# A change to a kernel

A Trainium2 kernel in raw Bass for eight cores. Each change is traced through the code before it is run; then its result is given, and at the end why.

## The inputs

From the reference program:

~~~python
D_MODEL = 4096
BATCH = 4
SEQ = 2048
DEPTH = 1
SGU_WIDTH = D_MODEL
SGU_GROUPS = 16
SGU_GROUP_DIM = SGU_WIDTH // SGU_GROUPS
CHUNK = 128
DIFF_HEADS = 16
DIFF_HEAD_DIM = D_MODEL // (2 * DIFF_HEADS)
DIFF_V_DIM = 2 * DIFF_HEAD_DIM
DIFF_QK_WIDTH = DIFF_HEADS * 2 * DIFF_HEAD_DIM
DIFF_WIDTH = DIFF_HEADS * DIFF_V_DIM
Q_BLOCK = 128
D_FF = 11008
CONV_WIDTH = 3
EPS = 1e-6
NEG_INF = -1e30
IN_SPLITS = (SGU_WIDTH, SGU_WIDTH, DIFF_QK_WIDTH, DIFF_QK_WIDTH, DIFF_WIDTH, SGU_WIDTH, DIFF_WIDTH)
IN_WIDTH = sum(IN_SPLITS)
kernel_name = "hybrid_sgu_diffattn_convffn_adaln"
def setup_inputs(seed: int = 0) -> dict:
    key = jax.random.key(seed)
    ks = jax.random.split(key, 24)
    L, D, F = DEPTH, D_MODEL, D_FF
    nrm = lambda k, shape, s: jax.random.normal(k, shape, jnp.float32) * s
    return {
        "x": nrm(ks[0], (BATCH, SEQ, D), 1.0),
        "c": nrm(ks[1], (BATCH, D), 1.0),
        "w_ada": nrm(ks[2], (L, D, 6 * D), 0.5 * D ** -0.5),
        "b_ada": nrm(ks[3], (L, 6 * D), 0.02),
        "norm1_g": 1.0 + nrm(ks[4], (L, D), 0.02),
        "norm2_g": 1.0 + nrm(ks[5], (L, D), 0.02),
        "w_in": nrm(ks[6], (L, D, IN_WIDTH), D ** -0.5),
        "sgu_norm_g": 1.0 + nrm(ks[7], (L, SGU_WIDTH), 0.02),
        "w_spatial": nrm(ks[8], (L, SGU_GROUPS, CHUNK, CHUNK), CHUNK ** -0.5),
        "b_spatial": 1.0 + nrm(ks[9], (L, SGU_GROUPS, CHUNK), 0.02),
        "q_norm_g": 1.0 + nrm(ks[10], (L, DIFF_HEAD_DIM), 0.02),
        "k_norm_g": 1.0 + nrm(ks[11], (L, DIFF_HEAD_DIM), 0.02),
        "lambda_q1": nrm(ks[12], (L, DIFF_HEAD_DIM), 0.1),
        "lambda_k1": nrm(ks[13], (L, DIFF_HEAD_DIM), 0.1),
        "lambda_q2": nrm(ks[14], (L, DIFF_HEAD_DIM), 0.1),
        "lambda_k2": nrm(ks[15], (L, DIFF_HEAD_DIM), 0.1),
        "subln_g": 1.0 + nrm(ks[16], (L, DIFF_V_DIM), 0.02),
        "w_out": nrm(ks[17], (L, D, D), D ** -0.5),
        "w_ff_up": nrm(ks[18], (L, D, 2 * F), D ** -0.5),
        "conv_w": nrm(ks[19], (L, CONV_WIDTH, 2 * F), CONV_WIDTH ** -0.5),
        "conv_b": nrm(ks[20], (L, 2 * F), 0.02),
        "w_ff_down": nrm(ks[21], (L, F, D), F ** -0.5),
    }
~~~

## The kernel

This version passes the check below. Parts that the changes do not touch are left out, as marked.

~~~python
# ... lines 1 to 4 stand in the diff
import concourse.mybir as mybir
from concourse.bass_utils import run_bass_kernel_spmd
F32 = mybir.dt.float32
BF16 = mybir.dt.bfloat16
I32 = mybir.dt.int32
AF = mybir.ActivationFunctionType
ALU = mybir.AluOpType
AX = mybir.AxisListType
EPS = 1e-6
# ... lines 14 to 18 left out
def even_tiles(n, mx):
    k = -(-n // mx)
    out, t = [], 0
    for i in range(k):
        w = n // k + (1 if i < n % k else 0)
        out.append((t, w))
        t += w
    return out
class Cfg:
    def __init__(self, D=4096, H=16, S=2048, F=11008, B=4, CUT=1128):
        self.D, self.H, self.S, self.F, self.B, self.CUT = D, H, S, F, B, CUT
        self.FC, self.FFC = D // 128, F // 128
        self.BASE = CUT // 128 * 128
        assert D == 256 * H and CUT % 2 == 0 and CUT > self.BASE
# ... lines 33 to 37 left out
        for name, w in [("ali", self.NALI), ("subg", 256), ("cT", self.FC), ("bada", 6 * self.FC), ("n1g", self.FC), ("n2g", self.FC),
                        ("sgug", self.FC), ("qg", 1), ("kg", 1), ("lam", 4), ("eps", 1),
                        ("convw", 3 * 2 * self.FFC), ("convb", 2 * self.FFC)]:
            o[name] = (n, w)
            n += w
        self.coff, self.NCST = o, n
class Role:
    def __init__(self, c, half):
# ... lines 46 to 58 left out
        for b in range(self.nlb):
            s, e = max(b * 128, self.qo), min(b * 128 + 128, self.lt)
            self.qblocks.append((self.lb0 + b, s - b * 128, e - s, s - self.qo))
# ... lines 62 to 70 left out
class SemPool:
    def __init__(self, nc, stack):
        self.nc, self.stack, self.h = nc, stack, []
    def get(self, i):
        while len(self.h) <= i:
            self.h.append(self.stack.enter_context(self.nc.semaphore(f"s{len(self.h)}")))
        return self.h[i]
class Buf:
    __slots__ = ("name", "last_w", "readers", "over")
    def __init__(self, name, over=()):
        self.name, self.last_w, self.readers, self.over = name, None, {}, list(over)
class Op:
    __slots__ = ("eng", "fns", "deps", "sem", "val", "needs_sig", "is_dma", "idx")
class Prog:
# ... lines 85 to 94 left out
    def op(self, eng, fns, reads=(), writes=(), dsem=None, deps=(), acc=False):
        if callable(fns):
            fns = [fns]
        o = Op()
        o.eng, o.fns, o.is_dma = eng, fns, dsem is not None
        o.sem = o.val = None
        o.needs_sig = False
        o.idx = self.nops
        self.nops += 1
        dd = {id(d): d for d in deps if d is not None}
        for b in reads:
            if b.last_w is not None:
                dd[id(b.last_w)] = b.last_w
        for b in writes:
            for ob in b.over:
                if ob.last_w is not None:
                    dd[id(ob.last_w)] = ob.last_w
                for r in ob.readers.values():
                    dd[id(r)] = r
            b.over = []
            if b.last_w is not None and not (acc and b.last_w.eng == eng and not b.last_w.is_dma):
                dd[id(b.last_w)] = b.last_w
            for r in b.readers.values():
                dd[id(r)] = r
        o.deps = list(dd.values())
        for d in o.deps:
            d.needs_sig = True
        key = ("dma", o.idx) if o.is_dma else eng
        for b in reads:
            b.readers[key] = o
        for b in writes:
            b.last_w = o
            b.readers = {}
        if o.is_dma:
            o.sem = dsem
            dsem.count += 16 * len(fns)
            o.val = dsem.count
            o.needs_sig = True
        self.q[eng].append(o)
        return o
# ... lines 135 to 169 left out
class Arena:
    def __init__(self, ap, lo, hi):
        self.ap, self.top, self.hi = ap, lo, hi
    def alloc(self, shape, dt):
        n = 1
        for s in shape[1:]:
            n *= s
        words = n if dt != BF16 else (n + 1) // 2
        off = self.top
        self.top += words
        assert self.top <= self.hi, f"arena overflow {self.top} > {self.hi}"
        v = self.ap[:, off:off + words]
        if dt != F32:
            v = v.bitcast(dt)[:, 0:n]
        if len(shape) == 3:
            v = v.rearrange("p (a b) -> p a b", a=shape[1])
        elif len(shape) == 4:
            v = v.rearrange("p (a b c) -> p a b c", a=shape[1], b=shape[2])
        return v
class Ring:
    def __init__(self, P, A, name, n, shape, dt, dma=False, over=(), views=None):
# ... lines 191 to 198 left out
class Front:
    def __init__(self, X, dst, Bd, src, tiles, A, nx):
        c, P = X.c, X.P
        self.X, self.dst, self.Bd, self.src, self.tiles, self.FC = X, dst, Bd, src, tiles, c.FC
# ... lines 203 to 206 left out
        self.acc = A.alloc([128, n], F32)
# ... lines 208 to 223 left out
    def raw(self, ti, fc):
        X, P = self.X, self.X.P
# ... lines 226 to 230 left out
        av = self.acc[:, a:a + w]
        if fc == 0:
            P.op("act", lambda e: e.activation(out=av, in_=xv, func=AF.Square), reads=[xb], writes=[self.Bacc[ti]])
        else:
# ... lines 235 to 237 left out
            P.op("dve", lambda e: e.tensor_tensor(out=av, in0=av, in1=qv, op=ALU.add), reads=[self.sq.b[q]], writes=[self.Bacc[ti]])
        if fc == self.FC - 1:
            X.later(3000, lambda: self.roots(ti), [("rs", ti)])
    def roots(self, ti):
        X, P = self.X, self.X.P
        assert X.cur == LNEXP
        a, w = self.tiles[ti]
        D = X.c.D
        bk = X.bank()
        blocks = [(b, min(128, a + w - b)) for b in range(a, a + w, 128)]
        for i, (b, m) in enumerate(blocks):
            self.token_sum(ti, b, m, self.X.ps[0:m, bk * 512 + 2 * i:bk * 512 + 2 * i + 2], bk)
        full = [x for x in blocks if x[1] == 128]
        for bs in ([full] if full else []) + [[x] for x in blocks if x[1] < 128]:
            i, m = blocks.index(bs[0]), bs[0][1]
            src = X.ps[0:m, bk * 512 + 2 * i:bk * 512 + 2 * (i + len(bs))].rearrange("p (a b) -> p a b", b=2)[:, :, 0:1]
            self.invert(src, self.rsT[0:m, bs[0][0] // 128:bs[0][0] // 128 + len(bs)].rearrange("p (a b) -> p a b", b=1), m, bk, self.BrsT[ti])
        bk2 = X.bank()
        o = X.ps[:, bk2 * 512:bk2 * 512 + w]
        P.op("pe", lambda e: e.matmul(o, lhsT=X.ones_f, rhs=self.acc[:, a:a + w], start=True, stop=True), reads=[self.Bacc[ti], X.Bones], writes=[X.Bps[bk2]])
        self.invert(o, self.rsb[:, a:a + w], 128, bk2, self.Brsb[ti])
    def token_sum(self, ti, b, m, o, bk):
        X = self.X
        X.P.op("pe", lambda e: e.matmul(o, lhsT=self.acc[:, b:b + m], rhs=X.ones_f[:, 0:2], start=True, stop=True), reads=[self.Bacc[ti], X.Bones], writes=[X.Bps[bk]], acc=True)
    def invert(self, src, dst, m, bk, B):
        X, P = self.X, self.X.P
        P.op("act", lambda e: e.activation(out=dst, in_=src, func=AF.Ln, bias=X.cc("eps")[0:m, :], scale=1.0 / X.c.D), reads=[X.Bps[bk], X.Bcst], writes=[B])
# ... lines 265 to 269 left out
    def final(self, ti, fc):
        X, P = self.X, self.X.P
# ... lines 272 to 275 left out
        P.op("dve", lambda e: e.scalar_tensor_tensor(out=xv, in0=xv, scalar=X.s1c[:, fc:fc + 1], in1=self.rsb[:, a:a + w], op0=ALU.mult, op1=ALU.mult),
             reads=[self.Brsb[ti], X.Bs1], writes=[xb])
        P.op("act", lambda e: e.activation(out=self.dst[:, fc, a:a + w], in_=xv, func=AF.Identity, bias=X.modT[:, fc:fc + 1], scale=1.0),
             reads=[xb, X.Bmod[0]], writes=[self.Bd[ti]], acc=True)
# ... lines 280 to 283 left out
class Ctx:
    def __init__(self, c, r, P, T, arena, AW, ps):
        self.c, self.r, self.P, self.T, self.arena, self.AW, self.ps = c, r, P, T, arena, AW, ps
        self.Bps = [Buf(f"ps{i}") for i in range(8)]
        self.clk = 0.0
        self.delayed = []
        self.pend = set()
        self.bg = None
        self.bg_every = 1e9
        self.bg_last = 0.0
# ... lines 294 to 299 stand in the diff
        while True:
            due = [d for d in self.delayed if d[0] <= self.clk]
            if not due:
                break
            d = min(due, key=lambda x: (x[0], x[1]))
            self.delayed.remove(d)
            self.done(d)
# ... lines 307 to 312 stand in the diff
        except StopIteration:
            self.bg = None
    def bg_set(self, gen, every):
        self.bg_drain()
        self.bg, self.bg_every, self.bg_last = gen, every, self.clk
    def bg_drain(self):
        while self.bg is not None:
            self.bg_step()
            self.clk_idle(300)
# ... lines 322 to 325 left out
    def later(self, ns, fn, keys):
        self.pend |= set(keys)
        self.delayed.append((self.clk + ns, len(self.delayed) + self.P.nops * 1000, fn, frozenset(keys)))
    def done(self, d):
        d[2]()
        for k in d[3]:
            if k[0] == "ps":
# ... lines 333 to 339 left out
    def force(self, key):
        while key in self.pend:
            d = min(self.delayed, key=lambda x: (x[0], x[1]))
            self.delayed.remove(d)
            self.done(d)
    def take(self, ring):
        k = ring.next()
        self.force((id(ring), k))
        return k
    def flush(self):
        self.bg_drain()
        while self.delayed:
            self.clk = max(self.clk, min(d[0] for d in self.delayed))
            self.tick(0)
    def bank(self):
        free = [k for k in range(self.nbank) if k not in self.busy]
        ks = [k for k in free if ("ps", k) not in self.pend]
        if not ks:
            self.force(("ps", min(free, key=lambda x: self.bank_use[x])))
            return self.bank()
        k = min(ks, key=lambda x: self.bank_use[x])
        self.bank_use[k] = self.bank_i
        self.bank_i += 1
        return k
    def mm(self, bk, out, pairs, reads, ncols, sub=4):
        n = len(pairs)
        self.busy.add(bk)
        for s in range(0, n, sub):
            fns = [(lambda e, l=l, rr=rr, i=i: e.matmul(out, lhsT=l, rhs=rr, start=(i == 0), stop=(i == n - 1)))
                   for i, (l, rr) in list(enumerate(pairs))[s:s + sub]]
            self.P.op("pe", fns, reads=reads, writes=[self.Bps[bk]], acc=True)
# ... lines 371 to 373 left out
    def cc(self, name, i=0, w=1):
        o, _ = self.c.coff[name]
        return self.cst[:, o + i:o + i + w]
    def setup(self):
        c, r, P, T = self.c, self.r, self.P, self.T
        FC = c.FC
        AW = self.AW
        small = Arena(self.arena, 0, AW)
        self.modT = small.alloc([128, 6 * FC], F32); self.Bmod = [Buf(f"mod{i}") for i in range(6)]
        self.s1c = small.alloc([128, FC], F32); self.s2c = small.alloc([128, FC], F32)
        self.Bs1, self.Bs2 = Buf("s1"), Buf("s2")
# ... lines 385 to 391 stand in the diff
        self.WR0 = self.MID - WRW
        self.R2 = self.SMALL
        self.R1 = self.R2 + max(FC * r.lt // 2, 12288)
        mid = Arena(self.arena, self.MID, AW)
        self.cst = mid.alloc([128, c.NCST], F32); self.Bcst = Buf("cst")
        self.ones_f = mid.alloc([128, 128], F32); self.ones_b = mid.alloc([128, 128], BF16); self.Bones = Buf("ones")
        self.ident = mid.alloc([128, 128], BF16); self.tri = mid.alloc([128, 128], BF16); self.Bid = Buf("id")
        self.scb = mid.alloc([128, FC], BF16); self.Bsc = Buf("scb")
# ... lines 400 to 405 stand in the diff
                    lambda e: e.dma_start(out=self.tri, in_=T["msk"][:, 1, :])], writes=[self.Bid], dsem=idt)
        P.op("dve", lambda e: e.memset(self.ones_f, 1.0), writes=[self.Bones])
        P.op("dve", lambda e: e.memset(self.ones_b, 1.0), writes=[self.Bones])
# ... lines 409 to 414 stand in the diff
        P.op("pe", lambda e: e.matmul(self.ps[:, 0:2], lhsT=self.ones_f, rhs=self.lp, start=True, stop=True),
             reads=[self.Blam, self.Bones], writes=[self.Bps[0]])
        P.op("act", lambda e: e.activation(out=self.le, in_=self.ps[:, 0:2], func=AF.Exp), reads=[self.Bps[0]], writes=[self.Blam])
        P.op("dve", lambda e: e.tensor_tensor(out=self.lt_, in0=self.le[:, 1:2], in1=self.le[:, 0:1], op=ALU.subtract),
             reads=[self.Blam], writes=[self.Blam])
        P.op("dve", lambda e: e.tensor_scalar_add(out=self.neglam, in0=self.lt_, scalar1=-LAMBDA_INIT), reads=[self.Blam], writes=[self.Blam])
        P.op("dve", lambda e: e.tensor_scalar_add(out=self.omlam, in0=self.neglam, scalar1=1.0), reads=[self.Blam], writes=[self.Blam])
        P.op("dve", lambda e: e.tensor_scalar_mul(out=self.cc("subg", 0, 256), in0=self.cc("subg", 0, 256), scalar1=1.0 - LAMBDA_INIT),
             reads=[self.Bcst], writes=[self.Bcst])
        self.wr = Ring(P, None, "w", 3, None, BF16, dma=True,
                       views=[Arena(self.arena, self.WR0 + k * self.SW, self.MID).alloc([128, FC, 256], BF16) for k in range(3)])
# ... lines 426 to 429 left out
    def tab(self, name):
        if self.cur != name:
            self.force("norm")
            self.cur = name
            self.P.op("act", lambda e: e.preload_act_table_set(name))
    def w_issue(self, now):
        P = self.P
        while self.issued < len(self.stream):
            i = self.issued
# ... lines 439 to 444 stand in the diff
            self.issued += 1
    def w_run(self, units):
        self.stream = units
        self.slot_of, self.before = [], []
        used = [-1] * len(self.wr.v)
        for i, u in enumerate(units):
            k = min(range(u[2]) if isinstance(u[2], int) else u[2], key=lambda x: used[x])
            self.slot_of.append(k)
            self.before.append(used[k])
            used[k] = i + (u[5] if len(u) > 5 else 0)
        for i, u in enumerate(units):
            self.w_issue(i)
            if u[3] is not None:
                u[3]()
            u[1](self.wr.v[self.slot_of[i]], self.wr.b[self.slot_of[i]])
    def together(self, units, run):
        held = []
        def member(i, u):
            def consume(wv, wb):
                held.append((wv, wb))
                if i == len(units) - 1:
                    run(held)
            return (u[0], consume, u[2], u[3], u[4], len(units) - 1 - i)
        return [member(i, u) for i, u in enumerate(units)]
    def ada_unit(self, part, p):
        c, P = self.c, self.P
        FC = c.FC
        gi = part * (c.D // 256) + p
        def consume(wv, wb):
            bk = self.bank()
            o = self.ps[:, bk * 512:bk * 512 + 2]
            for l in range(2):
                self.mm(bk, o[:, l:l + 1], [(wv[:, kc, l * 128:(l + 1) * 128], self.scb[:, kc:kc + 1]) for kc in range(FC)],
                        [wb, self.Bsc], 1, sub=FC)
            j = part * FC + 2 * p
            P.op("dve", lambda e: e.tensor_tensor(out=self.modT[:, j:j + 2], in0=o, in1=self.cc("bada", j, 2), op=ALU.add),
                 reads=[self.Bps[bk], self.Bcst], writes=[self.Bmod[part]], acc=True)
            if part in (1, 4):
                dst, g, Bd = (self.s1c, "n1g", self.Bs1) if part == 1 else (self.s2c, "n2g", self.Bs2)
                P.op("dve", lambda e: e.scalar_tensor_tensor(out=dst[:, 2 * p:2 * p + 2], in0=self.modT[:, j:j + 2], scalar=1.0,
# ... lines 485 to 490 stand in the diff
        tw_max = max(w for _, w in tiles)
        rings = [Ring(P, Ax, f"xin{i}", min(24, (Ax.hi - Ax.top) // tw_max), [128, tw_max], F32, dma=True, over=ov)
                 for i, (Ax, ov) in enumerate([(AX1, over1), (AX2, over2)])]
        sq = Ring(P, A, "sq", 2, [128, tw_max], F32, over=over)
        acc = A.alloc([128, tw_max], F32); Bacc = Buf("acc", over)
        rs = [A.alloc([128, w], F32) for _, w in tiles]
        Brs = [Buf(f"rs{i}", over) for i in range(len(tiles))]
        def load(xin, ti, fc):
# ... lines 499 to 503 left out
        def one(ti, fc, xv, xb):
            w = tiles[ti][1]
            q = sq.next()
            tgt, Bt = (acc[:, 0:w], Bacc) if fc == 0 else (sq.v[q][:, 0:w], sq.b[q])
            P.op("act", lambda e: e.activation(out=tgt, in_=xv, func=AF.Square), reads=[xb], writes=[Bt])
            if fc:
                P.op("dve", lambda e: e.tensor_tensor(out=acc[:, 0:w], in0=acc[:, 0:w], in1=tgt, op=ALU.add), reads=[Bt], writes=[Bacc])
            if fc == FC - 1:
                bk = self.bank()
                o = self.ps[:, bk * 512:bk * 512 + w]
                P.op("pe", lambda e: e.matmul(o, lhsT=self.ones_f, rhs=acc[:, 0:w], start=True, stop=True),
                     reads=[Bacc, self.Bones], writes=[self.Bps[bk]])
                P.op("act", lambda e: e.activation(out=rs[ti], in_=o, func=AF.Ln, bias=self.cc("eps"), scale=1.0 / D),
                     reads=[self.Bps[bk], self.Bcst], writes=[Brs[ti]])
                P.op("act", lambda e: e.activation(out=rs[ti], in_=rs[ti], func=AF.Exp, scale=-0.5), writes=[Brs[ti]])
        def two(ti, fc, xv, xb):
            a, w = tiles[ti]
            P.op("dve", lambda e: e.scalar_tensor_tensor(out=xv, in0=xv, scalar=self.s1c[:, fc:fc + 1], in1=rs[ti],
                                                         op0=ALU.mult, op1=ALU.mult), reads=[Brs[ti], self.Bs1], writes=[xb])
            P.op("act", lambda e: e.activation(out=dst[:, fc, a:a + w], in_=xv, func=AF.Identity, bias=self.modT[:, fc:fc + 1], scale=1.0),
                 reads=[xb, self.Bmod[0]], writes=[Bd[ti]], acc=True)
        def steps(fn, xin):
            todo = [(ti, fc) for ti in range(len(tiles)) for fc in range(FC)]
            got = {}
            def step(i):
                for j in range(len(got), min(i + xin.n, len(todo))):
                    got[j] = load(xin, *todo[j])
                fn(todo[i][0], todo[i][1], *got[i])
            return [lambda i=i: step(i) for i in range(len(todo))]
# ... lines 533 to 538 left out
    def norm_epi(self, bk, o, w, gname, dst, Bdst, after=None, key=None):
        P = self.P
        sqb = self.sqb
        a = self.take(sqb)
        P.op("act", lambda e: e.activation(out=sqb.v[a][:, 0:w], in_=o, func=AF.Square), reads=[self.Bps[bk]], writes=[sqb.b[a]])
        def rest():
            assert self.cur == LNEXP
            xb = self.bank()
            xo = self.ps[:, xb * 512:xb * 512 + w]
            P.op("pe", lambda e: e.matmul(xo, lhsT=self.ones_b, rhs=sqb.v[a][:, 0:w], start=True, stop=True),
                 reads=[sqb.b[a], self.Bones], writes=[self.Bps[xb]])
            q = self.rq.next()
            rv = self.rq.v[q][:, 0:w]
            P.op("act", lambda e: e.activation(out=rv, in_=xo, func=AF.Ln, bias=self.cc("eps"), scale=1.0 / 128), reads=[self.Bps[xb], self.Bcst], writes=[self.rq.b[q]])
            P.op("act", lambda e: e.activation(out=rv, in_=rv, func=AF.Exp, scale=-0.5), writes=[self.rq.b[q]])
            P.op("dve", lambda e: e.scalar_tensor_tensor(out=dst, in0=o, scalar=self.cc(gname), in1=rv, op0=ALU.mult, op1=ALU.mult),
                 reads=[self.Bps[bk], self.rq.b[q], self.Bcst], writes=[Bdst], acc=True)
            if after:
                after()
        self.later(min(2500, 0.45 * self.c.FC * w / 2.4), rest, [("ps", bk), (id(sqb), a), "norm"] + ([key] if key else []))
    def gemm_f(self, wv, wb, hb, Bh, htiles, off, tiles, epi):
        for l in range(2):
            for (t0, w) in tiles:
                bk = self.bank()
                o = self.ps[:, bk * 512:bk * 512 + w]
                self.mm(bk, o, [(wv[:, kc, l * 128:(l + 1) * 128], hb[:, kc, off + t0:off + t0 + w]) for kc in range(self.c.FC)],
                        [wb] + self.tile_bufs(Bh, htiles, off + t0, w), w)
                epi(l, t0, w, bk, o)
    def gemm_t(self, wv, wb, hb, Bh, htiles, lt, epi, span=None):
        lo, hi = span or (0, lt)
        for b in range(lo // 128, -(-hi // 128)):
            m = min(128, lt - b * 128)
            bk = self.bank()
            o = self.ps[0:m, bk * 512:bk * 512 + 256]
            self.mm(bk, o, [(hb[:, kc, b * 128:b * 128 + m], wv[:, kc, :]) for kc in range(self.c.FC)],
                    [wb] + self.tile_bufs(Bh, htiles, b * 128, m), 256, sub=8)
            epi(b, m, bk, o)
    def mixer(self):
        c, r, P, T = self.c, self.r, self.P, self.T
        D, H, FC = c.D, c.H, c.FC
        W = lambda kind, h: T["w_in"][kind * (D // 256) + h]
        OU, OVA, OQ, OK, OVB, OGA, OGB = range(7)
# ... lines 581 to 590 stand in the diff
        Bvs = [[Buf(f"vcs{h}_{b}") for b in range(-(-r.lk // 128))] for h in range(H)]
        if r.half == 0:
            n0, hx, src = LT, hloc, T["x_loc"]
            AF1 = A1
        else:
            n0, src = r.ctx, T["x_ctx"]
            hx = A1.alloc([128, FC, n0], BF16)
            AF1 = Arena(self.arena, self.R2, self.R1)
        tiles0 = tiles_of(n0, 384)
        NT = len(tiles0)
        B0 = [Buf(f"h{i}") for i in range(NT)]
        fr = Front(self, hx, B0, src, tiles0, AF1, 12)
        st = Ring(P, A1, "st", 4 if r.half else 12, [128, 512 if r.half else 256], BF16, dma=True)
        for k in range(3, 5):
            self.wr.v.append(AF1.alloc([128, FC, 256], BF16))
            self.wr.b.append(Buf(f"w{k}"))
            self.wr.s.append(P.dsem(f"w{k}"))
        over1 = fr.bufs + st.b + self.wr.b[3:]
        blk = 256 / 2.4 + 2.5
        def scale_unit(p, u):
            def consume(wv, wb):
                u[1](wv, wb)
                for fc in range(2 * p, 2 * p + 2):
                    fr.raw(0, fc)
            return (u[0], consume, 5, None, 4)
        units = [scale_unit(p, u) for p, u in enumerate(scale)]
        def v_raw(h, wv, wb, span):
            def epi(b, m, bk, o):
                ti = b * 128 // 384
                self.force(("rs", ti))
                k = self.take(st)
                dv = st.v[k][0:m, 0:256]
                P.op("dve", lambda e: e.tensor_scalar_mul(out=dv, in0=o, scalar1=fr.rsT[0:m, b:b + 1]), reads=[self.Bps[bk], fr.BrsT[ti]], writes=[st.b[k]])
                P.op("sp", lambda e: e.dma_start(out=T["vc_s"][h][0:m, b, :], in_=dv), reads=[st.b[k]], writes=[Bvs[h][b]], dsem=st.s[k])
            self.gemm_t(wv, wb, hx, B0, tiles0, n0, epi, span)
        def v_first(held):
            for ti, (a, w) in enumerate(tiles0):
# ... lines 628 to 630 left out
                for h, (wv, wb) in enumerate(held):
                    v_raw(h, wv, wb, (a, a + w))
        def v_last(held):
            P.op("dve", lambda e: e.tensor_copy(out=self.shb, in_=self.modT[:, 0:FC]), reads=[self.Bmod[0]], writes=[self.Bshb])
            fr.again()
            for ti, (a, w) in enumerate(tiles0):
                for i, (wv, wb) in enumerate(held):
# ... lines 638 to 641 left out
        units += self.together([(W(OVB, h), None, 5, None, 4) for h in range(ng)], v_first)
        mid = [v_unit(h) for h in range(ng, H - ng)]
        left = [(u[0], u[1], 5, None, 4) for u in shift]
        for i, u in enumerate(mid):
            n = -(-len(left) // (len(mid) - i + 1))
            units += left[:n] + [u]
# ... lines 648 to 653 left out
        else:
# ... lines 655 to 672 left out
            def k_ctx(h, wv, wb, tiles):
                def epi(l, t0, w, bk, o):
                    k = self.take(st)
                    dv = st.v[k][:, 0:w]
                    def after():
                        P.op("sp", lambda e: e.dma_start(out=T["kc_s"][h][:, l, t0:t0 + w], in_=dv), reads=[st.b[k]], writes=[Bks[h].setdefault((l, t0), Buf(f"kcs{h}_{l}_{t0}"))], dsem=st.s[k])
# ... lines 679 to 693 left out
        def va_bufs():
            self.force("norm")
            A = A1 if r.half == 0 else Arena(self.arena, self.R1, self.WR0)
# ... lines 697 to 745 left out
        def head_bufs():
            va = self.vst.b + [self.Bjunk, self.Bssq, self.Brv]
            A = Arena(self.arena, self.R1, self.WR0)
# ... lines 749 to 947 left out
        self.By = [Buf(f"ys{h}") for h in range(H)]
# ... lines 949 to 953 left out
        for h in range(H):
            k = h % 2
            def ck(wv, wb, h=h, k=k):
                if h == 0:
                    self.nbank = 4
                    for b in range(4, 8):
                        self.force(("ps", b))
# ... lines 961 to 972 left out
            def cv(wv, wb, h=h, k=k):
                v_bias(h, wv, wb)
                def epi(b, m, bk, o):
                    self.force("bias")
                    P.op("dve", lambda e: e.tensor_tensor(out=hd["V"].v[k][0:m, r.lb0 + b, 0:256], in0=o, in1=self.vb.v[0][0:m, :], op=ALU.subtract),
                         reads=[self.Bps[bk], self.vb.b[0]], writes=[hd["V"].b[k]], acc=True)
# ... lines 979 to 981 left out
                self.force("head")
            def gate(name, func):
                def f(wv, wb, h=h):
                    self.tab("gelu_and_others" if func == AF.Gelu else "sigmoid_and_others")
                    def epi(l, t0, w, bk, o):
                        P.op("act", lambda e: e.activation(out=hd[name].v[0][:, l, t0:t0 + w], in_=o, func=func), reads=[self.Bps[bk]], writes=[hd[name].b[0]], acc=True)
# ... lines 988 to 992 left out
                    (W(OGA, h), gate("gA", AF.Sigmoid), True), (W(OU, h), gate("u", AF.Gelu), True)]
        places = [i for i, x in enumerate(seq) if x[2]]
        at = {places[n * len(places) // len(ada_late)]: u for n, u in enumerate(ada_late)} if ada_late else {}
        assert len(at) == len(ada_late) or len(places) < len(ada_late)
        for i, x in enumerate(seq):
            units.append((x[0], x[1], 3, None, 2))
            if i in at:
                ada_late.remove(at[i])
# ... lines 1001 to 1006 stand in the diff
            def f():
                for _ in range(n):
                    try:
                        next(self.last)
                    except StopIteration:
                        return
                    self.tick(700)
            return f
        nn = -(-(nitems + 2) // max(1, len(ada_hold)))
        for i, u in enumerate(ada_hold):
# ... lines 1017 to 1022 left out
            units.append((u[0], u[1], 3, pre, 2))
# ... lines 1024 to 1031 left out
        return units
    def load_y(self, h0, h1):
        c, r, P = self.c, self.r, self.P
        if h0 == 0:
            self.hy = Arena(self.arena, self.R2, self.R1).alloc([128, c.FC, r.nq], BF16)
            self.Bhy = [Buf(f"hy{h}", self.hloc_buf if h == 0 else []) for h in range(c.H)]
        for h in range(h0, h1):
            assert self.By[h].last_w is not None
# ... lines 1040 to 1046 left out
    def out_proj(self):
        c, r, P, T = self.c, self.r, self.P, self.T
        FC, D, NQ = c.FC, c.D, r.nq
        xx = {}
        Bx1 = [[Buf(f"x1_{fc}_{i}") for i in range(len(r.qtiles))] for fc in range(FC)]
        self.Bx1 = Bx1
        def bufs():
            A = Arena(self.arena, self.R1 + FC * NQ // 2, self.WR0)
            tw = max(w for _, w in r.qtiles)
            xx["acc"] = A.alloc([128, NQ], F32)
            xx["Bacc"] = [Buf(f"acc{i}", self.head_all) for i in range(len(r.qtiles))]
            xx["x"] = Ring(P, A, "xo", min(6, (self.WR0 - A.top) // tw), [128, tw], F32, dma=True, over=self.head_all)
            xx["sq"] = self.cst[:, 0:tw]
            xx["Bsq"] = Buf("sqo", [self.Bcst])
            self.x_bufs = xx["x"].b + xx["Bacc"]
            self.norm2_bufs(xx)
        np_ = D // 256
# ... lines 1064 to 1066 left out
        def load_x(cc, ti):
# ... lines 1068 to 1070 left out
            P.op("sp", lambda e: e.dma_start(out=xv, in_=T["x_loc"][cc * 128:(cc + 1) * 128, r.qo + t0:r.qo + t0 + w]), writes=[xx["x"].b[xi]], dsem=xx["x"].s[xi])
            return xi, xv, xx["x"].b[xi]
        def block(wv, wb, l, cc, ti, t0, w):
# ... lines 1074 to 1088 left out
            P.op("sp", lambda e: e.dma_start(out=T["x1_s"][cc * 128:(cc + 1) * 128, t0:t0 + w], in_=xv), reads=[xb], writes=[Bx1[cc][ti]], dsem=xx["x"].s[xi])
            av, ab = xx["acc"][:, t0:t0 + w], xx["Bacc"][ti]
# ... lines 1091 to 1096 left out
        def unit(p):
            def consume(wv, wb):
                if p == 0:
                    bufs()
                for l in range(2):
                    for ti, (t0, w) in enumerate(r.qtiles):
                        block(wv, wb, l, 2 * p + l, ti, t0, w)
            return (T["w_out"][p], consume, (1 - p % 2,), self.last_flush if p == 0 else None, 2)
        units = [unit(p) for p in range(np_)]
# ... lines 1106 to 1116 left out
    def norm2_bufs(self, xx):
        c, r, P, T = self.c, self.r, self.P, self.T
        FC, D, NQ = c.FC, c.D, r.nq
# ... lines 1120 to 1122 left out
        A = Arena(self.arena, self.WR0 + 2 * self.SW, self.MID)
# ... lines 1124 to 1160 left out
    def up_proj(self):
        c, r, P, T = self.c, self.r, self.P, self.T
        FC, FFC, NQ, NO = c.FC, c.FFC, r.nq, r.no
# ... lines 1164 to 1174 left out
        def bufs():
            A = Arena(self.arena, hi - tail_words, hi)
# ... lines 1177 to 1190 left out
        def conv(src, Bs, dst, Bd, ch):
            cw = lambda jj: self.cc("convw", jj * 2 * FFC + ch)
            P.op("dve", lambda e: e.tensor_scalar(out=dst, in0=src[:, 0:NO], scalar1=cw(0), scalar2=self.cc("convb", ch), op0=ALU.mult, op1=ALU.add),
                 reads=[Bs, self.Bcst], writes=[Bd])
            for jj in (1, 2):
                P.op("dve", lambda e, jj=jj: e.scalar_tensor_tensor(out=dst, in0=src[:, jj:NO + jj], scalar=cw(jj), in1=dst, op0=ALU.mult, op1=ALU.add),
                     reads=[Bs, self.Bcst], writes=[Bd])
        def block(wv, wb, l, dst, Bd, ti, t0, w):
            bk = self.bank()
            o = self.ps[:, bk * 512:bk * 512 + w]
            self.mm(bk, o, [(wv[:, kc, l * 128:(l + 1) * 128], self.h2[:, kc, t0:t0 + w]) for kc in range(FC)], [wb, self.Bh2[ti]], w, sub=FC)
            P.op("act", lambda e: e.activation(out=dst[:, z + t0:z + t0 + w], in_=o, func=AF.Copy), reads=[self.Bps[bk]], writes=[Bd], acc=True)
        def unit(ch):
            def consume(wv, wb):
                dsts = take()
                for ti in range(len(r.qtiles)):
                    tile(wv, wb, dsts, ti)
                rest(ch, dsts)
            return (T["w_up"][ch], consume, slots_of(ch), None, 0 if ch == 2 else 2)
        def slots_of(ch):
            return (1,) if ch == 0 else (0,) if ch == 1 else 3
        def take():
            out = []
            for n in ("g", "v"):
                k = bb[n].next()
                out.append((bb[n].v[k], bb[n].b[k]))
# ... lines 1217 to 1220 left out
        def rest(ch, dsts):
            (gv, Bg), (vv, Bv) = dsts
            cg, cv, sg = bb["cg"], bb["cv"], bb["sg"]
            conv(gv, Bg, cg.v[0], cg.b[0], ch)
            P.op("act", lambda e: e.activation(out=sg.v[0], in_=cg.v[0], func=AF.Silu), reads=[cg.b[0]], writes=[sg.b[0]])
            conv(vv, Bv, cv.v[0], cv.b[0], FFC + ch)
            if ch in self.pre:
                P.op("dve", lambda e: e.tensor_tensor(out=self.hb6[:, ch, :], in0=sg.v[0], in1=cv.v[0], op=ALU.mult), reads=[sg.b[0], cv.b[0]], writes=[self.Bpre[ch]])
            else:
                ks = bb["st"].next()
                P.op("dve", lambda e: e.tensor_tensor(out=bb["st"].v[ks], in0=sg.v[0], in1=cv.v[0], op=ALU.mult), reads=[sg.b[0], cv.b[0]], writes=[bb["st"].b[ks]])
                P.op("sp", lambda e: e.dma_start(out=T["act_s"][ch][:, 0:NO], in_=bb["st"].v[ks]), reads=[bb["st"].b[ks]], writes=[self.Bas[ch]], dsem=bb["st"].s[ks])
        def first_two(held):
            for ti in range(len(r.qtiles)):
                while ti not in self.normed:
                    if self.bg is None:
                        self.force("root")
                    else:
                        self.bg_step()
                if ti == len(r.qtiles) - 1:
                    self.bg_drain()
                    self.wr.b[2].over = list(self.xr_bufs)
                    self.tab("silu_and_others")
                if ti == 0:
                    bufs()
                    ds = [take() for _ in held]
                for (wv, wb), d in zip(held, ds):
                    tile(wv, wb, d, ti)
# ... lines 1249 to 1255 stand in the diff
        self.nbank = 8
        tw = max(w for _, w in r.otiles)
        KG = 11
        lo = self.SMALL
# ... lines 1260 to 1266 stand in the diff
        nx = min(5, (self.AW - top - 4 * KG * 64) // tw)
        A = Arena(self.arena, max(top, self.AW - (4 * KG * 64 + nx * tw)), self.AW)
        w6 = Ring(P, A, "w6", 4, [128, KG, 128], BF16, dma=True)
        for k in range(4):
            w6.b[k].over = dead(A.top - (4 - k) * KG * 64, A.top - (3 - k) * KG * 64)
        x0 = A.top
        xin = Ring(P, A, "x6", nx, [128, tw], F32, dma=True, over=dead(x0, self.AW))
        def chunk_bufs(a, b):
            return dead(lo + a * NO // 2, lo + b * NO // 2)
        runs = []
        for ch in range(FFC):
            kind = (ch in self.pre, tuple(id(b) for b in chunk_bufs(ch, ch + 1)))
            if runs and runs[-1][2] == kind and ch - runs[-1][0] < KG:
                runs[-1][1] = ch + 1
            else:
                runs.append([ch, ch + 1, kind])
        first = [self.wr.b[self.slot_of[-3]], self.wr.b[self.slot_of[-2]]]
        def rank(run):
# ... lines 1285 to 1289 left out
            return 3 if any(b in self.Bh2 or b in self.wr.b for b in bs) else 2
        runs.sort(key=lambda x: (rank(x), x[0]))
# ... lines 1292 to 1301 left out
        plan += [([cc], [(a, min(FFC, a + KG)) for a in range(0, FFC, KG)]) for cc in range(per, FC)]
        pieces = [(cc, a, b) for ccs, segs in plan for a, b in segs for cc in ccs]
        issued = [0]
        def issue(upto):
            while issued[0] <= min(upto, len(pieces) - 1):
                load_w(issued[0] % 4, *pieces[issued[0]])
                issued[0] += 1
        def load_w(k, cc, a, b):
            P.op("pool", lambda e: e.dma_start(out=w6.v[k][:, 0:b - a, :], in_=T["w_down"][cc][:, a:b, :]), writes=[w6.b[k]], dsem=w6.s[k])
        outs = []
        def load_x(cc, t0, w):
            xi = xin.next()
            P.op("sp", lambda e: e.dma_start(out=xin.v[xi][:, 0:w], in_=T["x1_s"][cc * 128:(cc + 1) * 128, r.halo + t0:r.halo + t0 + w]),
                 reads=self.Bx1[cc], writes=[xin.b[xi]], dsem=xin.s[xi])
            return xi
        def piece(k, a, b, t0, w, bk, begin, end):
            o = self.ps[:, bk * 512:bk * 512 + w]
            for s in range(a, b, 4):
                ks = list(range(s, min(b, s + 4)))
                P.op("pe", [(lambda e, kc=kc: e.matmul(o, lhsT=w6.v[k][:, kc - a, :], rhs=self.hb6[:, kc, t0:t0 + w], start=(begin and kc == a), stop=(end and kc == b - 1))) for kc in ks],
                     reads=[w6.b[k]] + [self.Bpre[x] for x in ks], writes=[self.Bps[bk]], acc=True)
        def store(cc, t0, w, bk, xi):
            xv = xin.v[xi][:, 0:w]
            P.op("dve", lambda e: e.scalar_tensor_tensor(out=xv, in0=self.ps[:, bk * 512:bk * 512 + w], scalar=self.modT[:, 5 * FC + cc:5 * FC + cc + 1],
                                                         in1=xv, op0=ALU.mult, op1=ALU.add), reads=[self.Bps[bk], self.Bmod[5]], writes=[xin.b[xi]])
            outs.append(P.op("sp", lambda e: e.dma_start(out=T["outT"][cc * 128:(cc + 1) * 128, t0:t0 + w], in_=xv), reads=[xin.b[xi]], dsem=xin.s[xi]))
        pi = 0
        for ccs, segs in plan:
            bks = {(cc, t): self.bank() for cc in ccs for t in range(len(r.otiles))}
            xs = {}
            for n, (a, b) in enumerate(segs):
                for cc in ccs:
                    issue(pi + 3)
                    if n == len(segs) - 1:
                        xs[cc] = [load_x(cc, t0, w) for t0, w in r.otiles]
                    for t, (t0, w) in enumerate(r.otiles):
                        piece(pi % 4, a, b, t0, w, bks[cc, t], n == 0, n == len(segs) - 1)
                    pi += 1
                    if n == len(segs) - 1:
                        for t, (t0, w) in enumerate(r.otiles):
                            store(cc, t0, w, bks[cc, t], xs[cc][t])
        return outs
    def emit(self):
# ... lines 1345 to 1350 stand in the diff
    c = cfg
    D, H, S, F, FC, FFC = c.D, c.H, c.S, c.F, c.FC, c.FFC
    nc = bass.Bass("TRN2", target_bir_lowering=False)
    dt_in = lambda n, s, d=F32: nc.dram_tensor(n, s, d, kind="ExternalInput").ap()
    scr = lambda n, s, d=BF16: nc.dram_tensor(n, s, d, kind="Internal").ap()
    NLB = max(r.nlb for r in c.roles)
    NQM = max(r.nq for r in c.roles)
    T = {
        "half": dt_in("half", [1, 1], I32),
        "x_loc": dt_in("x_loc", [D, c.LMAX]), "x_ctx": dt_in("x_ctx", [D, c.BASE]),
        "cst": dt_in("cst", [128, c.NCST]), "msk": dt_in("msk", [128, 2, 128], BF16),
        "wsT": dt_in("wsT", [H, 128, 128]), "bsp": dt_in("bsp", [H, 128]),
        "w_ada": dt_in("w_ada", [6 * D // 256, 128, FC * 256]), "w_in": dt_in("w_in", [7 * D // 256, 128, FC * 256]),
        "w_out": dt_in("w_out", [D // 256, 128, FC * 256]), "w_up": dt_in("w_up", [FFC, 128, FC * 256]),
        "w_down": dt_in("w_down", [FC, 128, FFC, 128]),
        "outT": nc.dram_tensor("outT", [D, c.NOMAX], F32, kind="ExternalOutput").ap(),
        "kc_s": scr("kc_s", [H, 128, 2, c.BASE]), "vc_s": scr("vc_s", [H, 128, max(c.BASE // 128, NLB), 256]),
        "vA_s": scr("vA_s", [H, 128, NLB, 256]), "y_s": scr("y_s", [H, 128, 2, NQM]),
        "x1_s": scr("x1_s", [D, NQM], F32), "act_s": scr("act_s", [FFC, 128, c.NOMAX]),
    }
    with ExitStack() as st:
        AW = 53184
        arena_t = st.enter_context(nc.sbuf_tensor("arena", [128, AW], F32))
        ps_t = st.enter_context(nc.psum_tensor("ps", [128, 4096], F32))
        pool = SemPool(nc, st)
        progs = []
        for r in c.roles:
            P = Prog(pool)
            Ctx(c, r, P, T, arena_t[:, :], AW, ps_t[:, :]).emit()
            progs.append(P)
        assert len(pool.h) < 250, len(pool.h)
# ... lines 1382 to 1404 left out
def shared_inputs(cfg, inp):
    c = cfg
    D, H, F, FC, FFC = c.D, c.H, c.F, c.FC, c.FFC
# ... lines 1408 to 1422 left out
def host_inputs(cfg, inp, core):
# ... lines 1424 to 1426 left out
    FC, FFC = c.FC, c.FFC
# ... lines 1428 to 1458 left out
    for core, res in enumerate(results):
# ... lines 1460 to 1474 left out
~~~

## The check

Each version is built for the chip and then run in the instruction-level simulator with its race detector on. The run must end, and the outputs must be finite and agree with the reference within bounds. A version can fail by a data race, a semaphore race, a deadlock, NaN or inf, wrong values, a read of memory that it has not written, or a refusal by the build. The simulator fills memory that was never written with NaN and refuses most reads of bytes that still belong to an earlier tile. The race detector takes semaphore waits and drains, with what follows from them, as order. Queue order serves between TensorE's matmuls and transposes, except in the row-tile case below; on another engine it does not order a compute instruction's write after an earlier compute instruction's read, whatever the distance. It also counts as data races, when nothing orders them, two engines on one PSUM bank and 32-partition quadrant, reads included; two matmuls from different row tiles of one tiling mode into one bank and quadrant; and two Pool instructions in which different Q7 cores both read or both write the same 16 partitions, the cores being counted from each operand's start partition. A wait on an engine's compute instruction covers its earlier compute instructions. Most reads of SBUF or PSUM bytes last written under another tensor's name are refused, padding included.

## Change 1, to the kernel above

~~~diff
--- before.py
+++ after.py
@@ -1,4 +1,5 @@
 import math
+import collections
 from contextlib import ExitStack
 import numpy as np
 import concourse.bass as bass
@@ -294,6 +295,7 @@
         self.bank_i = 0
         self.bank_use = [-1] * 8
         self.busy = set()
+        self.side, self.side_every, self.side_last = collections.deque(), 720.0, 0.0
         self.nbank = 8
     def tick(self, ns):
         self.clk += ns
@@ -307,6 +309,12 @@
         while self.bg is not None and self.clk - self.bg_last >= self.bg_every:
             self.bg_last += self.bg_every
             self.bg_step()
+        while self.side and self.clk - self.side_last >= self.side_every:
+            self.side_last += self.side_every
+            self.side.popleft()[1]()
+    def side_finish(self, key=None):
+        while any(key is None or x[0] == key for x in self.side):
+            self.side.popleft()[1]()
     def bg_step(self):
         try:
             next(self.bg)
@@ -385,7 +393,7 @@
         self.neglam = small.alloc([128, 1], F32); self.Blam = Buf("lam")
         self.lp = small.alloc([128, 2], F32); self.le = small.alloc([128, 2], F32); self.lt_ = small.alloc([128, 1], F32)
         self.SMALL = small.top
-        midw = c.NCST + 128 + 64 + 64 + 64 + 64 + FC // 2 + 64
+        midw = c.NCST + 256 + FC + 128 + 64 + 64 + 64 + 64 + FC // 2 + 64
         self.SW = max(FC * 128, 6 * max(w for _, w in r.qtiles) + r.nq)
         WRW = 3 * self.SW
         self.MID = AW - midw
@@ -400,6 +408,8 @@
         self.rvA = mid.alloc([128, r.nlb], F32); self.Brv = Buf("rvA")
         self.shb = mid.alloc([128, FC], BF16); self.Bshb = Buf("shb")
         self.omlam = mid.alloc([128, 1], F32)
+        self.scf = mid.alloc([128, FC], F32); self.Bscf = Buf("scf")
+        self.adacc = mid.alloc([128, 256], F32); self.Badacc = Buf("adacc")
         P.op("sp", lambda e: e.dma_start(out=self.cst, in_=T["cst"]), writes=[self.Bcst], dsem=P.dsem("cst"))
         idt = P.dsem("id")
         P.op("sp", [lambda e: e.dma_start(out=self.ident, in_=T["msk"][:, 0, :]),
@@ -409,6 +419,7 @@
         self.cur = None
         self.tab("silu_and_others")
         P.op("act", lambda e: e.activation(out=self.scb, in_=self.cc("cT", 0, FC), func=AF.Silu), reads=[self.Bcst], writes=[self.Bsc])
+        P.op("act", lambda e: e.activation(out=self.scf, in_=self.cc("cT", 0, FC), func=AF.Silu), reads=[self.Bcst], writes=[self.Bscf])
         self.tab(LNEXP)
         P.op("dve", lambda e: e.tensor_tensor(out=self.lp, in0=self.cc("lam", 0, 2), in1=self.cc("lam", 2, 2), op=ALU.mult),
              reads=[self.Bcst], writes=[self.Blam])
@@ -439,6 +450,7 @@
             if self.before[i] >= now or now < i - self.stream[i][4]:
                 break
             k = self.slot_of[i]
+            self.side_finish(id(self.wr.b[k]))
             src, dst = self.stream[i][0], self.wr.v[k]
             P.op("pool", lambda e, dst=dst, src=src: e.dma_start(out=dst.rearrange("p a b -> p (a b)"), in_=src),
                  writes=[self.wr.b[k]], dsem=self.wr.s[k])
@@ -485,6 +497,39 @@
                                                              in1=self.cc(g, 2 * p, 2), op0=ALU.add, op1=ALU.mult),
                      reads=[self.Bmod[part], self.Bcst], writes=[Bd], acc=True)
         return (self.T["w_ada"][gi], consume, 3, None, 2)
+    def ada_side(self, part, p):
+        c, P = self.c, self.P
+        FC = c.FC
+        gi = part * (c.D // 256) + p
+        def consume(wv, wb):
+            self.side_finish()
+            self.force("ada")
+            acc, Ba = self.adacc, self.Badacc
+            self.side_last = self.clk
+            def step(kc):
+                if kc == 0:
+                    P.op("dve", lambda e: e.tensor_scalar_mul(out=acc, in0=wv[:, 0, :], scalar1=self.scf[:, 0:1]), reads=[wb, self.Bscf], writes=[Ba])
+                else:
+                    P.op("dve", lambda e: e.scalar_tensor_tensor(out=acc, in0=wv[:, kc, :], scalar=self.scf[:, kc:kc + 1], in1=acc, op0=ALU.mult, op1=ALU.add),
+                         reads=[wb, self.Bscf], writes=[Ba], acc=True)
+                if kc == FC - 1:
+                    self.later(1500, end, ["ada"])
+            def end():
+                bk = self.bank()
+                o = self.ps[:, bk * 512:bk * 512 + 4]
+                P.op("pe", [(lambda e, l=l: e.matmul(o[:, 2 * l:2 * l + 2], lhsT=acc[:, l * 128:(l + 1) * 128], rhs=self.ones_f[:, 0:2], start=True, stop=True)) for l in range(2)],
+                     reads=[Ba, self.Bones], writes=[self.Bps[bk]])
+                j = part * FC + 2 * p
+                P.op("dve", lambda e: e.tensor_tensor(out=self.modT[:, j:j + 2].rearrange("p (a b) -> p a b", b=1), in0=o.rearrange("p (a b) -> p a b", a=2)[:, :, 0:1],
+                                                      in1=self.cc("bada", j, 2).rearrange("p (a b) -> p a b", b=1), op=ALU.add),
+                     reads=[self.Bps[bk], self.Bcst], writes=[self.Bmod[part]], acc=True)
+                if part == 4:
+                    P.op("dve", lambda e: e.scalar_tensor_tensor(out=self.s2c[:, 2 * p:2 * p + 2], in0=self.modT[:, j:j + 2], scalar=1.0,
+                                                                 in1=self.cc("n2g", 2 * p, 2), op0=ALU.add, op1=ALU.mult),
+                         reads=[self.Bmod[part], self.Bcst], writes=[self.Bs2], acc=True)
+            for kc in range(FC):
+                self.side.append((id(wb), lambda kc=kc: step(kc)))
+        return (self.T["w_ada"][gi], consume, 3, None, 2, 1)
     def fill(self, dst, Bd, src, t0, tiles, A, over, AX1, over1, AX2, over2):
         c, P = self.c, self.P
         FC, D = c.FC, c.D
@@ -581,10 +626,10 @@
         LT, NQ = r.lt, r.nq
         hloc = Arena(self.arena, self.R2, self.R1).alloc([128, FC, LT], BF16)
         A1 = Arena(self.arena, self.R1, self.WR0)
-        ada_late = [self.ada_unit(part, p) for part in (2, 3, 4, 5) for p in range(D // 256)]
-        hold = min(6, len(ada_late))
-        ada_hold = ada_late[len(ada_late) - hold:]
-        ada_late = ada_late[:len(ada_late) - hold]
+        hold = min(6, D // 256)
+        ada_late = [self.ada_side(part, p) for part in (2, 3, 4) for p in range(D // 256)]
+        ada_hold = [self.ada_unit(5, p) for p in range(hold)]
+        self.ada_up = [self.ada_side(5, p) for p in range(hold, D // 256)]
         NP = D // 256
         scale, shift = [self.ada_unit(1, p) for p in range(NP)], [self.ada_unit(0, p) for p in range(NP)]
         ng = 3 if H >= 8 else 1
@@ -1001,6 +1046,8 @@
                 units.append(at[i])
         units += ada_late
         def last_begin():
+            self.side_finish()
+            self.force("ada")
             self.tab(LNEXP)
             self.last = bg_items(H - 1)
         def last_steps(n):
@@ -1249,7 +1296,14 @@
             for ch, d in enumerate(ds):
                 rest(ch, d)
         units = [unit(ch) for ch in range(FFC)]
-        return self.together(units[:2], first_two) + units[2:]
+        out = self.together(units[:2], first_two)
+        at_ch = {4 + n * (FFC - 12) // max(1, len(self.ada_up)): u for n, u in enumerate(self.ada_up)}
+        assert len(at_ch) == len(self.ada_up) or not self.ada_up
+        for ch in range(2, FFC):
+            out.append(units[ch])
+            if ch in at_ch:
+                out.append(at_ch[ch])
+        return out
     def down(self):
         c, r, P, T = self.c, self.r, self.P, self.T
         FC, FFC, NO = c.FC, c.FFC, r.no
@@ -1260,7 +1314,7 @@
         top = lo + FFC * NO // 2
         regs = [(self.R1 - self.tail_words, self.R1, self.up_bufs + self.up_over), (self.R1, self.R1 + FC * r.nq // 2, self.Bh2),
                 (self.R1 + FC * r.nq // 2, self.WR0, self.head_all + self.x_bufs),
-                (self.MID, self.AW, [self.Bcst, self.Bones, self.Bid, self.Bsc, self.Brv])]
+                (self.MID, self.AW, [self.Bcst, self.Bones, self.Bid, self.Bsc, self.Brv, self.Bscf, self.Badacc])]
         regs += [(self.WR0 + k * self.SW, self.WR0 + (k + 1) * self.SW, [self.wr.b[k]]) for k in range(3)]
         def dead(x, y):
             return [b for (p, q, bs) in regs if p < y and x < q for b in bs]
@@ -1345,6 +1399,7 @@
         self.setup()
         units = self.mixer() + self.out_proj() + self.up_proj()
         self.w_run(units)
+        self.side_finish()
         self.flush()
         self.P.assign(self.down())
 def build(cfg):
~~~

### Trace

1. The hunks in order.
 - Import: `collections` is added.
 - `__init__`: a deque `self.side`, with `side_every` 720.0 and `side_last` 0.0.
 - `tick`: pops one side step per 720 ns of model clock. `side_finish(key)` pops until no entry with that key is left.
 - `setup`: `midw` grows by 256 + FC + 128. Two new buffers are added, `scf` [128, FC] F32 under `Bscf` and `adacc` [128, 256] F32 under `Badacc`. A second Silu writes `scf`.
 - `w_issue`: calls `side_finish(id(self.wr.b[k]))` before reloading slot k.
 - `ada_side`: a vector-engine form of the adaLN product, with FC steps into `adacc`, then two matmuls with `ones_f` into 4 columns of a bank, then the bias add.
 - `mixer`: parts 2, 3 and 4 become `ada_side`. Six units of part 5 stay `ada_unit`, and ten go to `self.ada_up`.
 - `last_begin`: finishes the side work and forces "ada".
 - `up_proj`: interleaves `ada_up` units. `down`: two more dead buffers. `emit`: a `side_finish()` before `flush`.

2. Are the new allocations backed, and does space hold? `scf` takes 32 words and `adacc` 256, 288 in all; `midw` grows by 256 + 32 + 128 = 416. `MID` and `WR0` move down by 416 words, 1664 bytes per partition. The totals rest on left-out lines. Each `alloc` asserts, and the growth is small, so no overflow can be shown.

3. Who writes `scf` before its first read? `P.op("act", ... out=self.scf ... func=AF.Silu), reads=[self.Bcst], writes=[self.Bscf])` does, after `self.tab("silu_and_others")` and before `self.tab(LNEXP)`, so the function is in the active table. Every step has `self.Bscf` in its reads, which carries the wait to the vector engine.

4. Are the operands legal? Step 0 is `tensor_scalar_mul` from a bf16 slot [128, 256] to an fp32 accumulator, with a [128, 1] fp32 scalar. Later steps are `scalar_tensor_tensor` with two SBUF tensors starting at partition 0. Starting both inputs in one quadrant avoids the two-input hang described by the Trainium skill's VectorE page. In `end`, each matmul has fp32 lhsT [128, 128] and rhs [128, 2], giving 2 columns. The add takes `o` viewed as [128, 2, 1] from PSUM and `bada` from SBUF, one PSUM input only. The operands are legal.

5. Do the two `start=True` matmuls in one bank disturb each other? Columns 0–1 and 2–3 are separate, complete groups. Clearing written-bits leaves the data of the first intact, and nothing accumulates afterwards. That suspicion closes.

6. Can a slot be reloaded while steps still read it? The sixth tuple element is 1, so `used[k] = i + 1`, and reissue needs `now > i + 1`. Before the DMA, `side_finish(id(self.wr.b[k]))` emits all remaining steps, each with `reads=[wb]`. The DMA then depends on the last vector reader, whose wait covers the earlier ones. Closed by that line.

7. Can a later unit overwrite `adacc` before `end` reads it? `consume` runs `self.side_finish()` and `self.force("ada")`, so `end` is emitted first. Step 0 of the next unit writes `Ba` without `acc`, so it depends on the matmul as reader. Closed.

8. Are consecutive steps of one unit ordered among themselves? For kc = 0, step 0 writes `Ba` without `acc`: deps are the slot DMA, `Bscf`'s writer and the old `Ba` accesses. For kc = 1 the op is
 `scalar_tensor_tensor(out=acc, in0=wv[:, kc, :], scalar=..., in1=acc, ...), reads=[wb, self.Bscf], writes=[Ba], acc=True`.
 It reads `acc` through `in1`, yet `Ba` is not in `reads`. On the write side, `op` has `if b.last_w is not None and not (acc and b.last_w.eng == eng and not b.last_w.is_dma)`. Here `acc` is True, `last_w` is step 0, its engine is "dve", and it is no DMA. The condition is false, so step 0 is not in `dd`. `Ba.readers` is empty, because no step registers as a reader. The deps of kc = 1 are just the slot DMA and the `scf` activation, both already met at kc = 0.

9. The same count holds at kc = 16, where `last_w` is step 15, and at kc = 31, where it is step 30. So 31 in-place updates per unit record no dependency on their predecessor. Step kc reads `acc`, and step kc + 1 writes the same 1024 bytes per partition: a write after an earlier read on the vector queue, which the check says queue order does not order at any distance. The value is also read after a write with no wait. The Trainium skill's VectorE page warns that the pipeline drain between vector operations does not make a same-engine read-after-write safe, and measured stale reads without a semaphore.

10. Could something between the steps restore order? Other vector instructions, with waits on later vector signals, may fall between two steps 720 ns apart, and a wait there would cover earlier steps. But `side_finish` pops the rest in one loop, `while any(...): self.side.popleft()[1]()`, with only step ops emitted, and the `tick` loop also pops twice in a row when the clock advances over 1440 ns. Spacing is no ordering rule in any case. Elsewhere the printed code marks such updates without `acc`: `conv` has `in1=dst` with `writes=[Bd]`, and `one` in `fill` adds into `acc` with `writes=[Bacc]`, so each gets its dependency. Lines 135 to 169, which turn deps into waits, are left out; a blanket wait there between all vector ops is not visible, and the recorded deps do not ask for one.

11. The ten `ada_up` units read `bada` in `end`, after `out_proj` has used `self.cst[:, 0:tw]` as `sq`. Does that region reach `bada` of part 5? If the offsets start at 0, `bada` starts at NALI + 256 + 32 = NALI + 288, and part 5 from p = 6 at NALI + 288 + 160 + 12 = NALI + 460. NALI and the largest `qtiles` width are in left-out lines, so a clobbered bias, giving wrong values, can be neither shown nor excluded.

12. Is part 4 complete before norm 2 uses `s2c`? `last_begin` runs `side_finish()` and `force("ada")` after the `ada_late` units are appended. Part 5 ends before `down` through `self.side_finish()` and `self.flush()`. In `up_proj` the unit positions run from 4 to 4 + 9·74//10 = 70, ten distinct values, so the assert holds.

13. Weighing: the fault of steps 8 and 9 appears with the first `ada_side` unit, early in the mixer, long before the bias question of step 11, and its missing dependency is there for every unit. The forecast is a data race on `adacc` between consecutive vector instructions. What stays uncertain is the unseen emission of waits.

Verdict before the run: it fails with a data race (chance of passing: 13 in 100).

### Result

The version failed with a data race.

~~~text
RaceCondition: Single-core race (core 0)
READ(arena) without proper synchronization with prior op WRITE(arena) which is DVE instruction #487, but this READ is only synchronized with DVE instructions through #486.
Prior Instruction I-150281 : DVE TensorScalarPtr out=[dt.float32@arena_set+52826:[[53184, 128], [1, 256]]] in=[dt.bfloat16@arena_set+85426:[[106368, 128], [1, 256]], dt.float32@arena_set+52794:[[53184, 128], [1, 1]]] op0=AluOpType.mult reverse0=False op1=AluOpType.bypass reverse1=False apply_transpose=False is_tensor_scalar_addr=False is_scalar_tensor_tensor=False is_tensor_tensor_scan=False negate_second_output=False 
Current Instruction I-150282 : DVE TensorScalarPtr out=[dt.float32@arena_set+52826:[[53184, 128], [1, 256]]] in=[dt.bfloat16@arena_set+85682:[[106368, 128], [1, 256]], dt.float32@arena_set+52795:[[53184, 128], [1, 1]], dt.float32@arena_set+52826:[[53184, 128], [1, 256]]] op0=AluOpType.mult reverse0=False op1=AluOpType.add reverse1=False apply_transpose=False is_tensor_scalar_addr=False is_scalar_tensor_tensor=True is_tensor_tensor_scan=False negate_second_output=False 
~~~

## Trying a fix

Steps 8 and 9 found this. Prior I-150281, DVE #487, is the kc = 0 write of `adacc` at 52826; current I-150282 is kc = 1, reading it through `in1`, ordered only through #486. A repair must record `last_w`, so `acc=True` has to go from the later steps.

~~~diff
--- before.py
+++ after.py
@@ -512,5 +512,5 @@
                 else:
                     P.op("dve", lambda e: e.scalar_tensor_tensor(out=acc, in0=wv[:, kc, :], scalar=self.scf[:, kc:kc + 1], in1=acc, op0=ALU.mult, op1=ALU.add),
-                         reads=[wb, self.Bscf], writes=[Ba], acc=True)
+                         reads=[wb, self.Bscf], writes=[Ba])
                 if kc == FC - 1:
                     self.later(1500, end, ["ada"])
~~~

Without `acc`, each of the 31 later steps per unit depends on its predecessor, as the updates in `conv` do; that wait orders both the read and the rewrite of `adacc`. No space or buffer is added. The added waits point only to earlier instructions of the same engine, so they close no cycle. The remaining risk is step 11: `sq` may overlay the part 5 bias if its width exceeds NALI + 460, which left-out lines decide. Chance of passing: 81 in 100.

The patched version passed the check.

The pass confirms the missing dependency and shows no clobbered `bada` value; the patched version was not run on a chip. The patch cures the fault and gives up no part of the change. "`acc=True` has to go" is too strong: listing `Ba` in `reads` would record `last_w` too. The forecast's bias risk rested on left-out lines, and so did the step from a recorded dependency to a wait, which lines 135 to 169 make. No other printed place needs mending.

## Why change 1 failed

DVE queue order does not order a read after a write: the check applies that rule, and the Trainium skill's VectorE page gives it.

On a chip it is unclear. The page calls the same-engine read-after-write unsafe and measured stale tails and scalars, but a 256-column in-place chain read in write order was not run. The original kernel lacks these lines: `ada_unit` sums on TensorE in PSUM.

The trace in hindsight. Step 8 decided it. Steps 1 and 2 are false in one figure: the 128 in `midw` already stood in the old line, so `midw` grows by 256 + FC = 288 words, 1152 bytes per partition, which is exactly what the two buffers take, and not by 416; the fault does not depend on it. Other counts hold: 31 updates per unit, 288 words allocated, and last position 4 + 666 // 10 = 70.

Step 9 put the write-after-read first; the message reports the read-after-write that the step named second. Step 10 rested on left-out lines 135 to 169; the message shows that they add no blanket wait. Step 11's bias doubt: the patched version keeps that layout and passes, so no clobber showed in the simulator. Step 2 also rested on left-out totals; the version built and ran as far as the race, and the patched version, with the same allocations, passes.

To carry over. When an op on an engine other than TensorE is added through a helper with a flag that skips same-engine write ordering, check that an op which sets the flag and rewrites its own input also lists that buffer as read, or is ordered after the buffer's last write in some other way.
